# A change to a kernel

A Trainium2 kernel in raw Bass. Each change is traced through the code before it is run; then its result is given, and at the end why.

## The inputs

From the reference program:

~~~python
D_MODEL = 1024
BATCH = 1
SEQ = 256
DEPTH = 1
DEC_BATCH = 8
DEC_SEQ = 1
PAST_LEN = 2048
PAGE_SIZE = 128
GDN_HEADS = 4
GDN_DK = 128
GDN_DV = 128
CONV_WIDTH = 4
GDN_CHUNK = 64
MLA_HEADS = 4
MLA_NOPE = 128
MLA_ROPE = 64
MLA_V = 128
MLA_Q_RANK = 384
MLA_KV_RANK = 256
ROPE_THETA = 10000.0
Q_BLOCK = 128
MLA_SCALE = (MLA_NOPE + MLA_ROPE) ** -0.5
MEM_TOKENS = 256
X_HEADS = 4
X_HEAD_DIM = D_MODEL // X_HEADS
N_EXPERTS = 32
TOP_K = 4
D_FF = D_MODEL
SWIGLU_LIMIT = 7.0
SWIGLU_ALPHA = 1.702
NORM_EPS = 1e-6
GDN_QK_W = GDN_HEADS * GDN_DK
GDN_V_W = GDN_HEADS * GDN_DV
CONV_CH = 2 * GDN_QK_W + GDN_V_W
MLA_OUT_W = MLA_HEADS * MLA_V
MIX_WIDTH = GDN_V_W + MLA_OUT_W
IN_SPLITS = (CONV_CH, GDN_V_W, GDN_HEADS, GDN_HEADS, MLA_Q_RANK, MLA_KV_RANK, MLA_ROPE)
IN_COLS = CONV_CH + GDN_V_W + 2 * GDN_HEADS + MLA_Q_RANK + MLA_KV_RANK + MLA_ROPE
kernel_name = 'hybrid_gdn_mla_xmem_moe_step'
~~~

The reference program's inputs, by name, type and shape:

~~~text
x_prompt: float32 [1, 256, 1024]
x_sample: float32 [8, 1, 1024]
state_gdn: float32 [1, 8, 4, 128, 128]
state_conv: float32 [1, 8, 3, 1536]
cache_latent: float32 [160, 1, 128, 256]
cache_krope: float32 [160, 1, 128, 64]
page_table: int32 [8, 16]
cache_mem_k: float32 [1, 8, 256, 4, 256]
cache_mem_v: float32 [1, 8, 256, 4, 256]
mem_prompt: float32 [1, 256, 1024]
norm_mix: float32 [1, 1024]
w_in: float32 [1, 1024, 2760]
conv_w: float32 [1, 4, 1536]
a_log: float32 [1, 4]
dt_bias: float32 [1, 4]
gdn_norm: float32 [1, 128]
q_norm: float32 [1, 384]
w_uq: float32 [1, 384, 4, 192]
kv_norm: float32 [1, 256]
w_uk: float32 [1, 256, 4, 128]
w_uv: float32 [1, 256, 4, 128]
w_out: float32 [1, 1024, 1024]
norm_x: float32 [1, 1024]
mem_norm: float32 [1, 1024]
w_xq: float32 [1, 1024, 1024]
w_xk: float32 [1, 1024, 1024]
w_xv: float32 [1, 1024, 1024]
w_xo: float32 [1, 1024, 1024]
norm_ffn: float32 [1, 1024]
w_router: float32 [1, 1024, 32]
b_router: float32 [1, 32]
w_e1: float32 [1, 32, 1024, 2048]
b_e1: float32 [1, 32, 2048]
w_e2: float32 [1, 32, 1024, 1024]
b_e2: float32 [1, 32, 1024]
norm_final: float32 [1024]
~~~

## The kernel

This version passes the check below. Parts that the changes do not touch are left out, as marked.

~~~python
from contextlib import ExitStack
import numpy as np
import concourse.bass as bass
from concourse import mybir
F32 = mybir.dt.float32
BF16 = mybir.dt.bfloat16
I32 = mybir.dt.int32
ALU = mybir.AluOpType
ACT = mybir.ActivationFunctionType
AX = mybir.AxisListType.X
P = 128
D = 1024
KD = D // P
SEQ, DEC = 256, 8
TOK = SEQ + DEC
NT = 3
ROWS = (P, P, DEC)
H = 4
CHUNK = 64
CONV = 1536
CB = CONV // P
TAPS = 4
REST = 1224
Z0, B0, A0, CQ0, CKV0, KR0 = 0, 512, 516, 520, 904, 1160
# ... lines 25 to 30 left out
XD = 256
MEM = 256
NE, TOPK = 32, 4
# ... lines 34 to 49 left out
ARENA = 45680
CACHED = (PAST // P) * (KVR + ROPE)
AT_WIN, AT_HEADS, AT_HIST = 0, 22528, 44032
# ... lines 53 to 84 left out
        self.sem, self.n = sem, 0
    def link(self, eng, ins):
        self.n += 1
        ins.then_inc(self.sem, 1)
        eng.wait_ge(self.sem, self.n)
class Arena:
    def __init__(self, tensor, at):
        self.tensor, self.at = tensor, at
    def take(self, shape, dt=F32):
        n = int(np.prod(shape[1:])) * (2 if dt is BF16 else 4) // 4
        ap = self.tensor[0:shape[0], self.at:self.at + n]
        self.at += n
        assert self.at <= self.tensor.shape[1], self.at
        if dt is not F32:
            ap = ap.bitcast(dt)
        if len(shape) > 2:
            names = "abcd"[:len(shape) - 1]
            ap = ap.rearrange(f"p ({' '.join(names)}) -> p {' '.join(names)}", **{k: n for k, n in zip(names, shape[1:])})
        return ap
def rep(ap, shape):
    return ap.unsqueeze(len(ap.shape)).broadcast_to(shape)
# ... lines 106 to 109 left out
def build(nc, x_prompt, x_sample, state_gdn, state_conv, cache_latent, cache_krope, page_table,
# ... lines 111 to 117 left out
    def sem(name, lasting=False):
        s = nc.alloc_semaphore(name)
        if not lasting:
            recent.append(s)
        return s
# ... lines 123 to 132 left out
    arena = keep("arena", [P, ARENA])
    small = keep("small", [P, 64])
    ps = nc.alloc_psum_tensor("ps", [P, 8, 512], F32)
# ... lines 136 to 138 left out
    dve_chain, act_chain, pool_chain = (Chain(sem(n, True)) for n in ("dve_steps", "act_steps", "pool_steps"))
    stored = sem("outputs_stored", True)
    n_stored = [0]
# ... lines 142 to 144 left out
    const_loaded, x_loaded, vec_loaded = sem("const_loaded"), sem("x_loaded", True), sem("vec_loaded")
# ... lines 146 to 178 left out
    def norm_steps(tag, src, tiles, gain_at, ready, ready_at, at, dst=None, kept=None, banks=range(8)):
        squared, varied, rooted, scaled = (sem(f"{tag}_{n}") for n in ("squared", "varied", "rooted", "scaled"))
        turned, emptied = sem(f"{tag}_turned"), sem(f"{tag}_emptied")
# ... lines 182 to 186 left out
        def squares(act):
            act.wait_ge(ready, ready_at)
            for t in tiles:
                act_chain.link(act, nc.scalar.activation(junk[0:ROWS[t], :], src[0:ROWS[t], t, :], ACT.Square,
                                                        accum_out=small[0:ROWS[t], t:t + 1]))
# ... lines 192 to 199 left out
        def scale(dve, i):
            t, place = tiles[i], i % 2 if kept is None else i
# ... lines 202 to 204 left out
        def turn(pe, i):
            r, place = ROWS[tiles[i]], i % 2 if kept is None else i
# ... lines 207 to 222 left out
    def normed_transposed(tag, src, tiles, *rest_of, **named):
        squares, factors, scale, turn, take_out = norm_steps(tag, src, tiles, *rest_of, **named)
# ... lines 225 to 243 left out
    rest = heads.take([P, NT, REST])
    AT_STATES = heads.at
# ... lines 246 to 250 left out
    sig = heads.take([P, CB, TOK])
# ... lines 252 to 360 left out
    AT_SLOTS = 2 * CACHED
    keepers = Arena(arena, AT_STATES)
    st = keepers.take([P, DEC * H, P])
    otok = keepers.take([P, NT, H, P])
# ... lines 365 to 367 left out
    gw = keepers.take([P, 8, NT * H])
# ... lines 369 to 437 left out
    with nc.Block() as block:
# ... lines 439 to 458 left out
        def _(act):
# ... lines 460 to 463 left out
            nc.scalar.copy(small[:, 60:61], small[:, 12:13]).then_inc(ml["squared"], 1)
            act.wait_ge(ml["var"], 1)
            nc.scalar.activation(small[:, 18:24], small[:, 18:24], ACT.Sqrt).then_inc(ml["root"], 1)
            for h in range(H):
                act.wait_ge(ml["proj"], h + 1)
                nc.scalar.copy(qnT[:, h, :], ps[:, h, 0:TOK]).then_inc(ml["proj_moved"], 1)
            for h in range(H):
                act.wait_ge(ml["k_made"], h + 1)
                nc.scalar.copy(knT[:, h, :], ps[:, h, 0:SEQ]).then_inc(ml["k_moved"], 1)
# ... lines 473 to 476 left out
        def _(dve):
# ... lines 478 to 486 left out
            nc.vector.tensor_scalar(small[:, 21:24], small[:, 15:18], 1.0 / KVR, EPS, ALU.mult, ALU.add).then_inc(ml["var"], 1)
            dve.wait_ge(ml["root"], 1)
# ... lines 489 to 498 left out
            nc.vector.tensor_scalar(idx, idxf, float(P // NPAGE), c_(C_SUB, 1), ALU.mult, ALU.add).then_inc(ml["idx"], 1)
            for t in range(NT):
                r = ROWS[t]
                dve.wait_ge(ml["turned"], t + 1)
# ... lines 503 to 519 left out
        def _(pe):
# ... lines 521 to 524 left out
            for t in range(NT):
# ... lines 526 to 531 left out
                pe.transpose(ps[0:ROPE, 2 * t + 1, 2 * P:2 * P + r], kr[0:r, t, :], i).then_inc(ml["turned"], 1)
# ... lines 533 to 560 left out
    ap = {n: sem("att_" + n) for n in ("scored", "max", "exp", "probs", "turned", "pt_ready", "out")}
    with nc.Block() as block:
        @block.tensor
        def _(pe):
# ... lines 565 to 568 left out
            last.then_inc(ap["scored"], 1)
# ... lines 570 to 583 left out
            pe.wait_ge(ap["probs"], 1)
            for h in range(H):
                for j in range(3):
                    last = pe.transpose(ps[:, h, j * P:(j + 1) * P], sc[:, h, j * P:(j + 1) * P], ident)
                last.then_inc(ap["turned"], 1)
# ... lines 589 to 594 left out
        def _(dve):
# ... lines 596 to 602 left out
            dve.wait_ge(ap["scored"], 1)
# ... lines 604 to 615 left out
            dve.wait_ge(ap["exp"], 1)
            link(nc.vector.reciprocal(small[:, 38:46], small[:, 38:46]))
            nc.vector.tensor_tensor(sc[:, :, 0:P], sc[:, :, 0:P], rep(small[:, 38:42], [P, H, P]), ALU.mult)
            nc.vector.tensor_tensor(sc[:, :, P:384], sc[:, :, P:384], rep(small[:, 42:46], [P, H, SEQ]), ALU.mult).then_inc(ap["probs"], 1)
            for h in range(H):
                dve.wait_ge(ap["turned"], h + 1)
# ... lines 622 to 626 left out
        def _(act):
            act.wait_ge(ap["max"], 1)
            for h in range(H):
                for j, (a, b) in enumerate(((0, P), (P, 384))):
                    i = j * H + h
                    act_chain.link(act, nc.scalar.activation(sc[:, h, a:b], sc[:, h, a:b], ACT.Exp, bias=mx[:, i:i + 1], scale=MLA_SCALE,
                                                             accum_out=small[:, 38 + i:39 + i]))
            nc.scalar.copy(small[:, 60:61], small[:, 38:39]).then_inc(ap["exp"], 1)
# ... lines 635 to 640 left out
    sq = Arena(arena, AT_STATES).take([P, 2 * H, TOK])
# ... lines 642 to 648 left out
    with nc.Block() as block:
# ... lines 650 to 659 left out
        def _(act):
            nc.scalar.activation(sq[:, :, :], qkv[:, 0:2 * H, :], ACT.Square).then_inc(g1["squared"], 1)
# ... lines 662 to 667 left out
            nc.scalar.activation(gw[:, 2, :], gw[:, 1, :], ACT.Exp).then_inc(g1["exp"], 1)
            act.wait_ge(g1["plus1"], 1)
            nc.scalar.activation(gw[:, 3, :], gw[:, 2, :], ACT.Ln).then_inc(g1["ln"], 1)
            act.wait_ge(g1["sums"], 1)
            for t in range(2):
                nc.scalar.activation(qTe[:, t].rearrange("p h n -> p (h n)"), ps[:, 1 + t, :], ACT.Exp).then_inc(g1["rows_exp"], 1)
            act.wait_ge(g1["sums_read"], 1)
            nc.scalar.activation(eg[:, :], gsb[:, :], ACT.Exp).then_inc(g1["exp_sums"], 1)
            act.wait_ge(g1["row_min"], 1)
            nc.scalar.activation(decT[:, :, :, :], decT[:, :, :, :], ACT.Exp).then_inc(g1["dec_exp"], 1)
        @block.vector
        def _(dve):
# ... lines 680 to 688 left out
            nc.vector.reciprocal(rk, rk).then_inc(g1["inverted"], 1)
# ... lines 690 to 693 left out
            nc.vector.tensor_tensor(gw[:, 1, :], gw[:, 1, :], gw[:, 0, :], ALU.min).then_inc(g1["neg_abs"], 1)
            dve.wait_ge(g1["exp"], 1)
            nc.vector.tensor_scalar(gw[:, 2, :], gw[:, 2, :], 1.0, None, ALU.add).then_inc(g1["plus1"], 1)
# ... lines 697 to 724 left out
            dve.wait_ge(g1["turned"], 1)
# ... lines 726 to 736 left out
        def _(pe):
# ... lines 738 to 769 left out
            last.then_inc(g1["turned"], 1)
# ... lines 771 to 778 left out
    sa = {n: sem("smla_" + n, True) for n in ("even_turned", "odd_turned", "even_moved", "odd_moved", "scored", "max", "exp",
                                              "p_turned", "pt_moved", "pv_done", "acc_moved")}
    def sampled_pe(pe, k):
# ... lines 782 to 795 left out
        def score():
# ... lines 797 to 799 left out
            if sm_ == 0 and sb > 0:
                pe.wait_ge(sa["exp"], sb)
# ... lines 802 to 808 left out
            last.then_inc(sa["scored"], 1)
# ... lines 810 to 817 left out
        if b > 0 and m == 1:
            pe.wait_ge(sa["exp"], b)
# ... lines 820 to 833 left out
    def sampled_dve(dve, k):
        b, m = k // 4, k % 4
        if b > 0 and m == 1:
            dve.wait_ge(sa["scored"], 4 * b)
            dve_chain.link(dve, nc.vector.tensor_reduce(lmax[:, b - 1:b], ps[:, 7, :], AX, ALU.max))
            nc.vector.tensor_scalar(nmax[:, b - 1:b], lmax[:, b - 1:b], -MLA_SCALE, None, ALU.mult).then_inc(sa["max"], 1)
        for p in range(2 if b < DEC else 0):
            dve.wait_ge(sa["odd_turned"], 2 * k + p + 1)
            if k >= 2:
                dve.wait_ge(sa["scored"], k - 1)
# ... lines 844 to 847 left out
    def sampled_act(act, k):
        b, m = k // 4, k % 4
        def even(p):
            act.wait_ge(sa["even_turned"], 2 * k + p + 1)
            if k >= 2:
                act.wait_ge(sa["scored"], k - 1)
            nc.scalar.copy(KT[:, k % 2, p, 0:3 * P], ps[:, 5, 0:3 * P]).then_inc(sa["even_moved"], 1)
        if b < DEC:
            even(0)
        if b > 0 and m == 1:
# ... lines 858 to 860 left out
            nc.scalar.activation(Pb[:, :], ps[:, 7, :], ACT.Exp, bias=nmax[:, b - 1:b], scale=MLA_SCALE,
                                 accum_out=lsum[:, b - 1:b]).then_inc(sa["exp"], 1)
        if b < DEC:
            even(1)
        if b > 0 and m == 3:
            act.wait_ge(sa["pv_done"], b)
            nc.scalar.copy(acc[:, b - 1, :], ps[:, 4, 0:KVR]).then_inc(sa["acc_moved"], 1)
# ... lines 868 to 891 left out
    with nc.Block() as block:
# ... lines 893 to 922 left out
        def _(act):
            for m in range(1, LEVELS):
                for t in range(2):
# ... lines 926 to 928 left out
                    nc.scalar.copy(Y[:, t], ps[:, t, :].rearrange("p (h n) -> p h n", h=H)).then_inc(y_moved, 1)
# ... lines 930 to 969 left out
    with nc.Block() as block:
# ... lines 971 to 979 left out
        def _(dve):
            for i in range(NC):
# ... lines 982 to 991 left out
                for h in range(H):
# ... lines 993 to 996 left out
                    else:
                        last = nc.vector.scalar_tensor_tensor(S[:, h, :], S[:, h, :], eg[:, a:a + 1], made, ALU.mult, ALU.add)
# ... lines 999 to 1001 left out
            for t in range(2):
                dve.wait_ge(o_made, t + 1)
                dve_chain.link(dve, nc.vector.tensor_copy(otok[:, t], ps[:, t, :].rearrange("p (h n) -> p h n", h=H)))
                rows = slice(CHUNK if t == 0 else 0, P)
                nc.vector.tensor_tensor(otok[rows, t], otok[rows, t], ps[rows, 2 + t, :].rearrange("p (h n) -> p h n", h=H), ALU.add)
        @block.tensor
        def _(pe):
# ... lines 1009 to 1025 left out
                    sampled_pe(pe, k)
            pe.wait_ge(s_ready, NC)
            for t in range(2):
# ... lines 1029 to 1036 stand in the diff
            sp.wait_ge(sm["updated"], H)
# ... lines 1038 to 1043 stand in the diff
        def _(pool):
            for k in range(STEP_HEAD, STEP_REST):
                sampled_pool(pool, k)
        @block.vector
        def _(dve):
            link = lambda ins: dve_chain.link(dve, ins)
            q_s, k_s, v_s = (qkv[:, i * H:(i + 1) * H, SEQ:TOK] for i in range(3))
            egs = eg[:, G_SMP:G_SMP + 32].rearrange("p (h b) -> p h b", h=H)
# ... lines 1052 to 1057 stand in the diff
            link(nc.vector.tensor_tensor(dT[:, :, :], sqk[:, :, :, 1], egs, ALU.mult))
            link(nc.vector.tensor_tensor(dT[:, :, :], v_s, dT[:, :, :], ALU.subtract))
            link(nc.vector.tensor_tensor(dT[:, :, :], dT[:, :, :], bs, ALU.mult))
            link(nc.vector.tensor_tensor(pr[:, :, :], dT[:, :, :], ps[:, 0, 64:96].rearrange("p (h b) -> p h b", h=H), ALU.mult))
            link(nc.vector.tensor_tensor(oT[:, :, :], sqk[:, :, :, 0], egs, ALU.mult))
            nc.vector.tensor_tensor(oT[:, :, :], oT[:, :, :], pr[:, :, :], ALU.add).then_inc(sm["delta"], 1)
            sampled_dve(dve, STEP_HEAD + 1)
            dve.wait_ge(sm["turned"], 1)
            nc.vector.tensor_copy(kts[:, :, :], ps[0:DEC, 1, :].rearrange("p (h n) -> p h n", h=H))
            link(nc.vector.tensor_copy(dts[:, :, :], ps[0:DEC, 2, :].rearrange("p (h n) -> p h n", h=H)))
            nc.vector.tensor_copy(otok[0:DEC, 2], ps[0:DEC, 3, :].rearrange("p (h n) -> p h n", h=H))
            for h in range(H):
                nc.vector.tensor_tensor(delta[:, h], rep1(dts[:, h, :], [DEC, DEC, P]), rep(c_(C_ID, DEC, DEC), [DEC, DEC, P]), ALU.mult).then_inc(sm["blocks"], 1)
            for h in range(H):
                dve.wait_ge(sm["outer"], h + 1)
                for b in range(DEC):
                    s = st[:, b * H + h, :]
                    last = nc.vector.scalar_tensor_tensor(s, s, eg[:, G_SMP + 8 * h + b:G_SMP + 8 * h + b + 1],
                                                          ps[:, 2 * (h % 2) + b // 4, (b % 4) * P:(b % 4 + 1) * P], ALU.mult, ALU.add)
# ... lines 1077 to 1080 left out
        def _(pe):
# ... lines 1082 to 1094 left out
            last.then_inc(sm["turned"], 1)
            sampled_pe(pe, STEP_HEAD + 1)
            for h in range(H):
                pe.wait_ge(sm["blocks"], h + 1)
                if h >= 2:
                    pe.wait_ge(sm["updated"], h - 1)
                for j in range(2):
                    last = pe.matmul(ps[:, 2 * (h % 2) + j, :], kts[:, h, :], delta[:, h, 4 * j:4 * j + 4, :], start=True, stop=True)
# ... lines 1103 to 1119 stand in the diff
            sp.dma_start(wout, w_out[0].rearrange("(k p) n -> p k n", p=P)).then_inc(wout_loaded, 16)
            sp.wait_ge(sa["pv_done"], DEC)
            sp.dma_start(memt, mem_prompt[0].rearrange("(t p) d -> p t d", p=P)).then_inc(mem_loaded, 16)
            sp.dma_start(wk, w_xk[0].rearrange("(k p) n -> p k n", p=P)).then_inc(wkv_loaded, 16)
        @block.gpsimd
        def _(pool):
            for k in range(STEP_REST, STEPS):
# ... lines 1127 to 1133 stand in the diff
                sampled_act(act, k)
# ... lines 1135 to 1146 stand in the diff
            for t in range(NT):
                dve.wait_ge(gn["turned"], t + 1)
                nc.vector.tensor_scalar(yT[:, 0:H, cols(t)], ps[:, t, :].rearrange("p (h n) -> p h n", h=H)[:, :, 0:ROWS[t]],
# ... lines 1150 to 1153 left out
        def _(pe):
            pe.wait_ge(gn["ready"], 1)
            for t in range(NT):
                for h in range(H):
                    r = ROWS[t]
                    last = pe.transpose(ps[:, t, h * P:h * P + r], otok[0:r, t, h, :], c_(C_ID, r, r))
                last.then_inc(gn["turned"], 1)
            for k in range(STEP_REST, STEPS):
                sampled_pe(pe, k)
    jn = {n: sem("join_" + n) for n in ("turned", "max", "exp", "coef", "coef_turned", "ready", "summed", "out_ready", "out")}
    with nc.Block() as block:
        place = Arena(arena, AT_HEADS)
        m8 = place.take([DEC, 4, 32])
        l8 = place.take([DEC, 4, 32])
        own, top, tot, tmp8 = (place.take([DEC, H]) for _ in range(4))
        coef8 = place.take([DEC, 4, 32])
        part = place.take([DEC, 4, H])
        ownm = place.take([DEC, DEC, H])
        csel = place.take([P, DEC, H])
        oLT = place.take([P, 2, DEC, H])
        @block.sync
        def _(sp):
            sp.wait_ge(jn["summed"], 1)
            sp.dma_start(res[:, 0:2, :], x_prompt[0].rearrange("(t p) d -> p t d", p=P)).then_inc(x_loaded, 16)
            sp.dma_start(res[0:DEC, 2, :], x_sample[:, 0, :]).then_inc(x_loaded, 16)
            sp.wait_ge(stored, n_stored[0])
        @block.tensor
        def _(pe):
            pe.transpose(ps[0:DEC, 0, 0:P], lmax, ident)
            pe.transpose(ps[0:DEC, 0, P:2 * P], lsum, ident).then_inc(jn["turned"], 1)
# ... lines 1184 to 1189 left out
            pe.wait_ge(jn["ready"], 1)
# ... lines 1191 to 1201 left out
        def _(act):
            act.wait_ge(jn["max"], 1)
            nc.scalar.activation(part, part, ACT.Exp, scale=MLA_SCALE)
            nc.scalar.activation(own, own, ACT.Exp, scale=MLA_SCALE).then_inc(jn["exp"], 1)
        @block.vector
        def _(dve):
            link = lambda ins: dve_chain.link(dve, ins)
            link(nc.vector.tensor_reduce(own, snew.rearrange("p b h -> p h b"), AX, ALU.add))
            nc.vector.memset(coef8, 0.0)
            dve.wait_ge(jn["turned"], 1)
            nc.vector.tensor_copy(m8.rearrange("p i n -> p (i n)"), ps[0:DEC, 0, 0:P])
            link(nc.vector.tensor_copy(l8.rearrange("p i n -> p (i n)"), ps[0:DEC, 0, P:2 * P]))
            link(nc.vector.tensor_reduce(top, m8[:, :, 0:H].rearrange("p i h -> p h i"), AX, ALU.max))
# ... lines 1215 to 1217 left out
            dve.wait_ge(jn["exp"], 1)
            link(nc.vector.tensor_tensor(l8[:, :, 0:H], l8[:, :, 0:H], part, ALU.mult))
            link(nc.vector.tensor_reduce(tot, l8[:, :, 0:H].rearrange("p i h -> p h i"), AX, ALU.add))
            link(nc.vector.tensor_tensor(tot, tot, own, ALU.add))
            link(nc.vector.reciprocal(tot, tot))
            link(nc.vector.tensor_tensor(own, own, tot, ALU.mult))
            nc.vector.tensor_tensor(coef8[:, :, 0:H], part, rep1(tot, [DEC, 4, H]), ALU.mult)
            nc.vector.tensor_tensor(ownm, rep1(own, [DEC, DEC, H]), rep(c_(C_ID, DEC, DEC), [DEC, DEC, H]), ALU.mult).then_inc(jn["coef"], 1)
            dve.wait_ge(jn["coef_turned"], 1)
            link(nc.vector.tensor_copy(csel, rep(ps[:, 1, 0:DEC], [P, DEC, H])))
            link(nc.vector.tensor_copy(oLT, ps[:, 2, 0:64].rearrange("p (k b h) -> p k b h", k=2, b=DEC)))
            nc.vector.tensor_tensor(csel, csel, rep1(c_(C_HEAD, H), [P, DEC, H]), ALU.mult).then_inc(jn["ready"], 1)
            dve.wait_ge(jn["summed"], 1)
            nc.vector.tensor_tensor(oLT, oLT, ps[:, 3, 0:64].rearrange("p (k b h) -> p k b h", k=2, b=DEC), ALU.add).then_inc(jn["out_ready"], 1)
# ... lines 1232 to 1234 left out
    def add_projection(tag, src, w, loaded, at, beside_sync, beside_vector, beside_vector_1=None, beside_tensor=None, beside_scalar=None):
        made = sem(f"{tag}_made")
        with nc.Block() as block:
            @block.sync
            def _(sp):
                beside_sync(sp)
            @block.scalar
            def _(act):
                if beside_scalar:
                    beside_scalar(act)
# ... lines 1245 to 1251 stand in the diff
                            last = pe.matmul(ps[0:ROWS[t], 2 * t + n, :], src[:, k, cols(t)], w[:, k, n * 512:(n + 1) * 512],
                                             start=(k == 0), stop=(k == KD - 1))
                        last.then_inc(made, 1)
                    if t == 0 and beside_tensor:
                        beside_tensor(pe)
                for k in range(KD):
                    for j in range(4):
                        last = pe.matmul(ps[32 * j:32 * j + DEC, 4, 0:D // 4], src[:, k, cols(2)], w[:, k, j * D // 4:(j + 1) * D // 4],
                                         start=(k == 0), stop=(k == KD - 1), tile_position=(0, 32 * j))
                last.then_inc(made, 1)
# ... lines 1262 to 1267 stand in the diff
                        r = res[0:ROWS[t], t, n * 512:(n + 1) * 512]
                        nc.vector.tensor_tensor(r, r, ps[0:ROWS[t], 2 * t + n, :], ALU.add)
                    if t == 0 and beside_vector_1:
                        beside_vector_1(dve)
                dve.wait_ge(made, 5)
                for j in range(4):
                    r = res[0:DEC, 2, j * D // 4:(j + 1) * D // 4]
# ... lines 1275 to 1281 stand in the diff
        factors(dve)
        scale(dve, 0)
        scale(dve, 1)
# ... lines 1285 to 1290 left out
    add_projection("mix_out", yT, wout, wout_loaded, 16, load_cross_weights, scale_memory, take_out_memory, turn_memory, squares)
    mk = Arena(arena, AT_QX).take([P, 2, D])
    mkT = Arena(arena, AT_MKT).take([P, KD, MEM])
    mv = Arena(arena, AT_MV).take([P, 2, D])
    qxT = Arena(arena, AT_QX).take([P, KD, TOK])
    oxT = xnT
    G = 4
    Kx = Arena(arena, AT_WK).take([P, G, 2, D])
    Vx = Arena(arena, AT_WV).take([P, G, 2, D])
# ... lines 1300 to 1305 stand in the diff
        def _(sp):
            sp.wait_ge(kv_moved, 8)
            store(sp, memk_prompt[0, 0].rearrange("(t p) h n -> p t (h n)", p=P), mk)
            store(sp, memv_prompt[0, 0].rearrange("(t p) h n -> p t (h n)", p=P), mv)
# ... lines 1310 to 1316 stand in the diff
            i = 0
            for w in range(2):
# ... lines 1319 to 1339 left out
        def _(dve):
            factors(dve)
            scale(dve, 0)
            for i in range(8):
# ... lines 1344 to 1346 left out
                if i < NT - 1:
                    scale(dve, i + 1)
# ... lines 1349 to 1355 left out
    ring = [arena[:, at:at + 2048] for at in AT_RING]
# ... lines 1357 to 1369 left out
    after_wxq = Arena(arena, AT_WXQ)
    scx = after_wxq.take([P, 8, MEM])
    pTx = after_wxq.take([P, H, 2, SEQ])
    X_SCALE = XD ** -0.5
    cx = {n: sem("cross_" + n) for n in ("q_made", "q_moved", "scored", "max", "exp", "probs", "turned", "pt_ready", "out", "out_moved")}
# ... lines 1375 to 1386 stand in the diff
                for k in range(KD):
                    last = pe.matmul(ps[:, c % 4, 0:TOK], wxq[:, k, c * P:(c + 1) * P], xnT[:, k, :], start=(k == 0), stop=(k == KD - 1))
                last.then_inc(cx["q_made"], 1)
            pe.wait_ge(cx["q_moved"], KD)
            for h in range(H):
# ... lines 1392 to 1400 stand in the diff
                last.then_inc(cx["turned"], 1)
            for k in range(KD):
                pe.wait_ge(cx["pt_ready"], k // 2 + 1)
                if k >= 4:
                    pe.wait_ge(cx["out_moved"], k - 3)
                for s in range(2):
                    last = pe.matmul(ps[:, 4 + k % 4, 0:SEQ], mv[:, s, k * P:(k + 1) * P], pTx[:, k // 2, s, :], start=(s == 0), stop=(s == 1))
# ... lines 1408 to 1430 stand in the diff
            for k in range(KD):
                dve.wait_ge(cx["out"], k + 1)
                nc.vector.tensor_copy(oxT[:, k, 0:SEQ], ps[:, 4 + k % 4, 0:SEQ]).then_inc(cx["out_moved"], 1)
    after_wxq = Arena(arena, AT_WXQ)
    KTx = after_wxq.take([P, 2, KD, MEM])
    qpad = after_wxq.take([P, KD, DEC, 32])
    pS = after_wxq.take([P, MEM])
    pST = after_wxq.take([P, 2, P])
    oS = after_wxq.take([P, D])
    sx = {n: sem("scross_" + n) for n in ("q_ready", "turned", "moved_act", "moved_dve", "scored", "max", "exp", "probs", "p_turned", "pt_ready",
                                          "out", "o_moved", "o_turned", "o_done")}
    with nc.Block() as block:
        @block.sync
        def _(sp):
            for n in (2, 3):
                fill(sp, n, 0)
            for b in range(G):
                sp.wait_ge(sx["scored"], b + 1)
# ... lines 1449 to 1451 left out
            for b in range(G):
                sp.wait_ge(sx["scored"], G + b + 1)
# ... lines 1454 to 1458 left out
        def _(pe):
            pe.wait_ge(sx["q_ready"], 1)
            for g in range(2):
                for b in range(G):
                    n = g * G + b
                    pe.wait_ge(kx_loaded[b], 16 * (g + 1))
                    for s in range(2):
# ... lines 1466 to 1473 left out
                        last.then_inc(sx["turned"], 1)
# ... lines 1475 to 1479 left out
                    last.then_inc(sx["scored"], 1)
                pe.wait_ge(sx["probs"], g + 1)
# ... lines 1482 to 1497 left out
        def _(act):
            for g in range(2):
                for m in range(2 * G * g, 2 * G * (g + 1)):
                    act.wait_ge(sx["turned"], m + 1)
                    n = m // 2
                    if n >= 2:
                        act.wait_ge(sx["scored"], n - 1)
                    nc.scalar.copy(KTx[:, n % 2, 0:4, (m % 2) * P:(m % 2 + 1) * P], ps[:, 2 * (m % 2), :].rearrange("p (k n) -> p k n", k=4)).then_inc(sx["moved_act"], 1)
                act.wait_ge(sx["max"], g + 1)
                nc.scalar.activation(pS[:, :], ps[:, 4, 0:MEM], ACT.Exp, bias=small[:, 46:47], scale=X_SCALE, accum_out=small[:, 47:48]).then_inc(sx["exp"], 1)
                act.wait_ge(sx["out"], g + 1)
                nc.scalar.copy(oS.rearrange("p (a n) -> p a n", a=2), ps[:, 6:8, :]).then_inc(sx["o_moved"], 1)
        @block.vector
        def _(dve):
# ... lines 1512 to 1516 left out
            for g in range(2):
                for m in range(2 * G * g, 2 * G * (g + 1)):
                    dve.wait_ge(sx["turned"], m + 1)
                    n = m // 2
                    if n >= 2:
                        dve.wait_ge(sx["scored"], n - 1)
                    nc.vector.tensor_copy(KTx[:, n % 2, 4:8, (m % 2) * P:(m % 2 + 1) * P], ps[:, 2 * (m % 2) + 1, :].rearrange("p (k n) -> p k n", k=4)).then_inc(sx["moved_dve"], 1)
                dve.wait_ge(sx["scored"], G * (g + 1))
                link(nc.vector.tensor_reduce(small[:, 46:47], ps[:, 4, 0:MEM], AX, ALU.max))
                nc.vector.tensor_scalar(small[:, 46:47], small[:, 46:47], -X_SCALE, None, ALU.mult).then_inc(sx["max"], 1)
                dve.wait_ge(sx["exp"], g + 1)
                link(nc.vector.reciprocal(small[:, 48:49], small[:, 47:48]))
                nc.vector.tensor_scalar(pS[:, :], pS[:, :], small[:, 48:49], None, ALU.mult).then_inc(sx["probs"], 1)
# ... lines 1530 to 1532 left out
                for h in range(H):
                    src = ps[:, 2 + h // 2, :].rearrange("p (k b n) -> p k b n", k=4, b=G)[:, 2 * (h % 2):2 * (h % 2) + 2, :, h]
                    last = nc.vector.tensor_copy(oxT[:, 2 * h:2 * h + 2, SEQ + g * G:SEQ + (g + 1) * G], src)
                last.then_inc(sx["o_done"], 1)
    early_moe = Arena(arena, AT_WXQ)
# ... lines 1538 to 1541 left out
    AT_MOE = early_moe.at
    bias = early_moe.take([NE, 3 * D])
    part = early_moe.take([NE, 3 * D], BF16)
    assert early_moe.at <= AT_WXO
    mo = {n: sem("moe_" + n, n.endswith("loaded")) for n in ("r_loaded", "b_loaded", "pick_loaded", "logits", "top", "exp", "sel", "pos", "rounds")}
    def load_router(sp):
        sp.dma_start(bias[:, 0:2 * D], b_e1[0]).then_inc(mo["b_loaded"], 16)
        sp.dma_start(bias[:, 2 * D:3 * D], b_e2[0]).then_inc(mo["b_loaded"], 16)
# ... lines 1550 to 1552 left out
    def split_biases(dve):
        dve.wait_ge(mo["b_loaded"], 32)
        for i in range(3):
            dve_chain.link(dve, nc.vector.tensor_copy(b1[i * NE:(i + 1) * NE, :], bias[:, :]))
# ... lines 1557 to 1563 stand in the diff
    LR = late_moe.take([P, NT, NE + 8])
    top = late_moe.take([P, NT, 8])
    sel = late_moe.take([P, NT, NE])
# ... lines 1567 to 1571 left out
    normed_transposed("ffn", res, (0, 1, 2), V_FFN, x_loaded, 64, late_moe.at, kept=xh)
    with nc.Block() as block:
# ... lines 1574 to 1590 left out
        def _(act):
            act.wait_ge(mo["top"], NT)
            for t in range(NT):
                r = ROWS[t]
                last = nc.scalar.activation(gate[0:r, t, :], LG[0:r, t, 0:NE], ACT.Exp, bias=cnt[0:r, t:t + 1])
            last.then_inc(mo["exp"], 1)
        @block.vector
        def _(dve):
# ... lines 1599 to 1613 left out
            dve.wait_ge(mo["exp"], 1)
# ... lines 1615 to 1634 left out
    PAIRS = NE // 2
# ... lines 1636 to 1644 left out
    lp = {n: sem("pair_" + n) for n in ("picked", "gathered", "xe_ready", "gt_turned", "gt_ready", "glu", "clipped", "joined", "sig", "act", "a_turned",
# ... lines 1646 to 1655 left out
    with nc.Block() as block:
# ... lines 1657 to 1760 left out
        def _(act):
            def pair(it):
                act.wait_ge(lp["gt_turned"], it + 1)
                nc.scalar.copy(gT[:, 0:2, :], ps[:, 4, 0:2 * P].rearrange("p (t n) -> p t n", t=2))
                nc.scalar.copy(gT[:, 2, 0:DEC], ps[:, 4, 2 * P:2 * P + DEC]).then_inc(lp["gt_ready"], 1)
                act.wait_ge(lp["glu"], it + 1)
                nc.scalar.activation(sg[:, :], glu[:, :], ACT.Sigmoid, scale=1.702).then_inc(lp["sig"], 1)
                act.wait_ge(lp["a_turned"], it + 1)
                nc.scalar.copy(aT[:, 0:4, :].rearrange("p k n -> p (k n)"), ps[:, 6, :]).then_inc(lp["a_act"], 1)
                wait_y(act, it)
                nc.scalar.copy(ye[:, 0:512], ps[:, 4, :]).then_inc(lp["y_act"], 1)
# ... lines 1772 to 1775 left out
        def _(dve):
            def tables(done):
                for x in range(2):
                    for t in range(NT):
                        q = ROWS[t]
                        io = c_(C_IOTA, SLOTS, q)
                        if type(done) is int:
                            place, mine = slice(x, x + 1), slice(x, x + 1)
                        else:
                            place, mine = bass.ds(done * 2 + x, 1), bass.ds((done % PAIRS) * 2 + x, 1)
# ... lines 1786 to 1794 left out
            def activation(it):
                wait_hidden(dve, it)
                hid = ps[:, 0:4, :].rearrange("p c (n j) -> p c n j", j=2)
                nc.vector.tensor_scalar(glu[:, :].rearrange("p (c n) -> p c n", c=4), hid[:, :, :, 0], 7.0, None, ALU.min).then_inc(lp["glu"], 1)
                nc.vector.tensor_scalar(lin[:, :].rearrange("p (c n) -> p c n", c=4), hid[:, :, :, 1], 7.0, -7.0, ALU.min, ALU.max).then_inc(lp["clipped"], 1)
                dve.wait_ge(lp["clipped"], it + 1)
                nc.vector.scalar_tensor_tensor(lin[:, :], lin[:, :], 1.0, glu[:, :], ALU.add, ALU.mult).then_inc(lp["joined"], 1)
                dve.wait_ge(lp["joined"], it + 1)
                dve.wait_ge(lp["sig"], it + 1)
                nc.vector.tensor_tensor(lin[:, :], lin[:, :], sg[:, :], ALU.mult).then_inc(lp["act"], 1)
            def add_outputs(it):
# ... lines 1806 to 1809 left out
                for t in range(NT):
                    for c in range(2):
# ... lines 1812 to 1814 left out
                        nc.vector.tensor_tensor(a, a, ps[0:ROWS[t], COMBINE_BANKS[i], :], ALU.add).then_inc(lp["added"], 1)
# ... lines 1816 to 1829 left out
    fn = {n: sem("final_" + n) for n in ("gain", "sq", "var", "root", "done")}
    with nc.Block() as block:
        place = Arena(arena, AT_MOE)
        nf, junk = place.take([P, D]), place.take([P, D])
        @block.sync
        def _(sp):
# ... lines 1836 to 1842 left out
            sp.wait_ge(stored, n_stored[0])
        @block.scalar
        def _(act):
            for t in range(NT):
                act_chain.link(act, nc.scalar.activation(junk[0:ROWS[t], :], res[0:ROWS[t], t, :], ACT.Square, accum_out=small[0:ROWS[t], t:t + 1]))
            nc.scalar.copy(small[:, 3:4], small[:, 3:4]).then_inc(fn["sq"], 1)
            act.wait_ge(fn["var"], 1)
            nc.scalar.activation(small[:, 4:7], small[:, 4:7], ACT.Sqrt).then_inc(fn["root"], 1)
        @block.vector
        def _(dve):
            dve.wait_ge(fn["sq"], 1)
            nc.vector.tensor_scalar(small[:, 4:7], small[:, 0:3], 1.0 / D, EPS, ALU.mult, ALU.add).then_inc(fn["var"], 1)
            dve.wait_ge(fn["root"], 1)
# ... lines 1856 to 1879 left out
~~~

## The check

Each version is built for the chip and then run in the instruction-level simulator with its race detector on. The run must end, and the outputs must be finite and agree with the reference within bounds. A version can fail by a data race, a semaphore race, a deadlock, NaN or inf, wrong values, a read of memory that it has not written, or a refusal by the build. The simulator fills memory that was never written with NaN and refuses most reads of bytes that still belong to an earlier tile.

## Change 1, to the kernel above

~~~diff
--- before.py
+++ after.py
@@ -1029,8 +1029,21 @@
                 for h in range(H):
                     last = pe.matmul(ps[:, t, h * P:(h + 1) * P], iT[:, t, h, :], vnew[:, t, h, :], start=True, stop=True)
                 last.then_inc(o_made, 1)
+    gn = {n: sem("gnorm_" + n) for n in ("sig", "var", "root", "ready", "turned")}
+    def gate_and_squares(dve, tiles, osq, sig):
+        link = lambda ins: dve_chain.link(dve, ins)
+        a, n = tiles[0], len(tiles)
+        o = otok[:, a:a + n].rearrange("p t h n -> p (t h) n")
+        z = rest[:, a:a + n, Z0:Z0 + H * P]
+        link(nc.vector.tensor_tensor(osq, o, o, ALU.mult))
+        link(nc.vector.tensor_reduce(gw[:, 0, H * a:H * (a + n)], osq, AX, ALU.add))
+        dve.wait_ge(gn["sig"], 1 + (a > 0))
+        link(nc.vector.tensor_tensor(sig, sig, z, ALU.mult))
+        link(nc.vector.tensor_tensor(o, o, sig.rearrange("p t (h n) -> p (t h) n", n=P), ALU.mult))
     sm = {n: sem("smp_" + n) for n in ("prod", "seen", "delta", "turned", "blocks", "outer", "updated", "o_ready", "moved")}
     with nc.Block() as block:
+        place = Arena(arena, AT_SLOTS)
+        osq01, sig01 = place.take([P, 2 * H, P]), place.take([P, 2, H * P])
         @block.sync
         def _(sp):
             store(sp, gdn_prompt[0, 0].rearrange("h k v -> k h v"), S[:, :, :])
@@ -1038,6 +1051,7 @@
             store(sp, gdn_sample[0].rearrange("b h k v -> k (b h) v"), st[:, :, :])
         @block.scalar
         def _(act):
+            nc.scalar.activation(sig01, rest[:, 0:2, Z0:Z0 + H * P], ACT.Sigmoid).then_inc(gn["sig"], 1)
             for k in range(STEP_HEAD, STEP_REST):
                 sampled_act(act, k)
         @block.gpsimd
@@ -1052,6 +1066,7 @@
             bs = gsb[:, G_BSMP:G_BSMP + 32].rearrange("p (h b) -> p h b", h=H)
             nc.vector.memset(otok[:, 2], 0.0)
             nc.vector.tensor_tensor(pr[:, :, :], q_s, k_s, ALU.mult).then_inc(sm["prod"], 1)
+            gate_and_squares(dve, (0, 1), osq01, sig01)
             sampled_dve(dve, STEP_HEAD)
             dve.wait_ge(sm["seen"], 1)
             sqk = ps[:, 0, 0:64].rearrange("p (h b j) -> p h b j", h=H, j=2)
@@ -1103,17 +1118,16 @@
                 last.then_inc(sm["outer"], 1)
                 for k in head_steps(h):
                     sampled_pe(pe, k)
-    gn = {n: sem("gnorm_" + n) for n in ("sig", "sq", "var", "root", "ready", "turned")}
     AT_WK, AT_MEMT, AT_MV, AT_WOUT, AT_WV, AT_WXQ, AT_WXO = 0, 8192, 10240, 12288, 20480, 28672, 36864
     AT_QX, AT_MKT = AT_WOUT + 3 * D, AT_WOUT + 3 * D + KD * TOK
     weight = lambda at: Arena(arena, at).take([P, KD, D])
     wk, wv, wout, wxq, wxo = (weight(at) for at in (AT_WK, AT_WV, AT_WOUT, AT_WXQ, AT_WXO))
     memt = Arena(arena, AT_MEMT).take([P, 2, D])
-    mem_loaded, wkv_loaded, wout_loaded, wx_loaded = (sem(n, True) for n in ("mem_loaded", "wkv_loaded", "wout_loaded", "wx_loaded"))
+    mem_loaded, wkv_loaded, wout_loaded, wxq_loaded, wxo_loaded = (
+        sem(n, True) for n in ("mem_loaded", "wkv_loaded", "wout_loaded", "wxq_loaded", "wxo_loaded"))
     with nc.Block() as block:
         place = Arena(arena, AT_HEADS)
-        osq = place.take([P, NT * H, P])
-        sig = place.take([P, NT, H * P])
+        osq, sig = place.take([P, H, P]), place.take([P, 1, H * P])
         o3 = otok[:, :, :, :].rearrange("p t h n -> p (t h) n")
         @block.sync
         def _(sp):
@@ -1127,7 +1141,7 @@
                 sampled_pool(pool, k)
         @block.scalar
         def _(act):
-            nc.scalar.activation(sig[:, :, :], rest[:, :, Z0:Z0 + H * P], ACT.Sigmoid).then_inc(gn["sig"], 1)
+            nc.scalar.activation(sig, rest[:, 2:3, Z0:Z0 + H * P], ACT.Sigmoid).then_inc(gn["sig"], 1)
             act.wait_ge(gn["var"], 1)
             nc.scalar.activation(gw[:, 1, :], gw[:, 1, :], ACT.Sqrt).then_inc(gn["root"], 1)
             for k in range(STEP_REST, STEPS):
@@ -1135,12 +1149,8 @@
         @block.vector
         def _(dve):
             link = lambda ins: dve_chain.link(dve, ins)
-            link(nc.vector.tensor_tensor(osq, o3, o3, ALU.mult))
-            link(nc.vector.tensor_reduce(gw[:, 0, :], osq, AX, ALU.add))
+            gate_and_squares(dve, (2,), osq, sig)
             nc.vector.tensor_scalar(gw[:, 1, :], gw[:, 0, :], 1.0 / P, EPS, ALU.mult, ALU.add).then_inc(gn["var"], 1)
-            dve.wait_ge(gn["sig"], 1)
-            link(nc.vector.tensor_tensor(sig[:, :, :], sig[:, :, :], rest[:, :, Z0:Z0 + H * P], ALU.mult))
-            link(nc.vector.tensor_tensor(o3, o3, sig[:, :, :].rearrange("p t (h n) -> p (t h) n", n=P), ALU.mult))
             dve.wait_ge(gn["root"], 1)
             link(nc.vector.reciprocal(gw[:, 1, :], gw[:, 1, :]))
             nc.vector.tensor_tensor(o3, o3, rep(gw[:, 1, :], [P, NT * H, P]), ALU.mult).then_inc(gn["ready"], 1)
@@ -1245,7 +1255,6 @@
             @block.tensor
             def _(pe):
                 pe.wait_ge(loaded, at)
-                pe.wait_ge(x_loaded, 64)
                 for t in range(2):
                     for n in range(2):
                         for k in range(KD):
@@ -1262,6 +1271,7 @@
             @block.vector
             def _(dve):
                 beside_vector(dve)
+                dve.wait_ge(x_loaded, 64)
                 for t in range(2):
                     for n in range(2):
                         dve.wait_ge(made, 2 * t + n + 1)
@@ -1275,7 +1285,7 @@
                     nc.vector.tensor_tensor(r, r, ps[32 * j:32 * j + DEC, 4, 0:D // 4], ALU.add)
     def load_cross_weights(sp):
         sp.dma_start(wv, w_xv[0].rearrange("(k p) n -> p k n", p=P)).then_inc(wkv_loaded, 16)
-        sp.dma_start(wxq, w_xq[0].rearrange("(k p) n -> p k n", p=P)).then_inc(wx_loaded, 16)
+        sp.dma_start(wxq, w_xq[0].rearrange("(k p) n -> p k n", p=P)).then_inc(wxq_loaded, 16)
     memT = Arena(arena, AT_WXO).take([P, KD, MEM])
     squares, factors, scale, turn, take_out = norm_steps("mem", memt, (0, 1), V_MEM, mem_loaded, 16, AT_WXO + KD * MEM, dst=memT, banks=(5, 6))
     def scale_memory(dve):
@@ -1300,6 +1310,7 @@
     kx_loaded = [sem(f"xkey{b}_loaded") for b in range(G)]
     vx_loaded = sem("xvalue_loaded")
     squares, factors, scale, turn, take_out = norm_steps("x", res, (0, 1, 2), V_X, x_loaded, 64, AT_WOUT, banks=(6, 7))
+    keys_stored = [0]
     kv_made, kv_moved, mk_turned = sem("kv_made"), sem("kv_moved"), sem("mk_turned")
     with nc.Block() as block:
         @block.sync
@@ -1310,7 +1321,7 @@
             for b in range(G):
                 sp.dma_start(Kx[:, b], cache_mem_k[0, b].rearrange("(s p) h n -> p s (h n)", p=P)).then_inc(kx_loaded[b], 16)
             sp.dma_start(Vx, cache_mem_v[0, 0:G].rearrange("b (s p) h n -> p b s (h n)", p=P)).then_inc(vx_loaded, 16)
-            sp.wait_ge(stored, n_stored[0])
+            keys_stored[0] = n_stored[0]
         @block.tensor
         def _(pe):
             pe.wait_ge(wkv_loaded, 32)
@@ -1375,12 +1386,12 @@
     with nc.Block() as block:
         @block.sync
         def _(sp):
-            sp.dma_start(wxo, w_xo[0].rearrange("(k p) n -> p k n", p=P)).then_inc(wx_loaded, 16)
+            sp.dma_start(wxo, w_xo[0].rearrange("(k p) n -> p k n", p=P)).then_inc(wxo_loaded, 16)
             for n in range(2):
                 fill(sp, n, 0)
         @block.tensor
         def _(pe):
-            pe.wait_ge(wx_loaded, 16)
+            pe.wait_ge(wxq_loaded, 16)
             for c in range(KD):
                 if c >= 4:
                     pe.wait_ge(cx["q_moved"], c - 3)
@@ -1392,9 +1403,9 @@
                 for q in range(2):
                     for k in range(2):
                         last = pe.matmul(ps[:, 4 + h, q * MEM:(q + 1) * MEM], qxT[:, 2 * h + k, q * P:(q + 1) * P], mkT[:, 2 * h + k, :], start=(k == 0), stop=(k == 1))
-            last.then_inc(cx["scored"], 1)
-            pe.wait_ge(cx["probs"], 1)
-            for h in range(H):
+                last.then_inc(cx["scored"], 1)
+            for h in range(H):
+                pe.wait_ge(cx["probs"], h + 1)
                 for q in range(2):
                     for s in range(2):
                         last = pe.transpose(ps[:, h, s * SEQ + q * P:s * SEQ + (q + 1) * P], scx[:, 2 * h + q, s * P:(s + 1) * P], ident)
@@ -1408,23 +1419,32 @@
                 last.then_inc(cx["out"], 1)
         @block.scalar
         def _(act):
+            act.wait_ge(stored, keys_stored[0])
             for c in range(KD):
                 act.wait_ge(cx["q_made"], c + 1)
                 nc.scalar.copy(qxT[:, c, :], ps[:, c % 4, 0:TOK]).then_inc(cx["q_moved"], 1)
-            act.wait_ge(cx["max"], 1)
-            for i in range(8):
-                act_chain.link(act, nc.scalar.activation(scx[:, i, :], ps[:, 4 + i // 2, (i % 2) * MEM:(i % 2 + 1) * MEM], ACT.Exp,
-                                                         bias=small[:, 30 + i:31 + i], scale=X_SCALE, accum_out=small[:, 38 + i:39 + i]))
-            nc.scalar.copy(small[:, 60:61], small[:, 38:39]).then_inc(cx["exp"], 1)
+            for h in range(H):
+                act.wait_ge(cx["max"], h + 1)
+                for i in (2 * h, 2 * h + 1):
+                    last = nc.scalar.activation(scx[:, i, :], ps[:, 4 + h, (i % 2) * MEM:(i % 2 + 1) * MEM], ACT.Exp,
+                                                bias=small[:, 30 + i:31 + i], scale=X_SCALE, accum_out=small[:, 38 + i:39 + i])
+                last.then_inc(cx["exp"], 1)
         @block.vector
         def _(dve):
             link = lambda ins: dve_chain.link(dve, ins)
-            dve.wait_ge(cx["scored"], 1)
-            link(nc.vector.tensor_reduce(small[:, 30:38], ps[:, 4:8, :].rearrange("p h (q n) -> p (h q) n", q=2), AX, ALU.max))
-            nc.vector.tensor_scalar(small[:, 30:38], small[:, 30:38], -X_SCALE, None, ALU.mult).then_inc(cx["max"], 1)
-            dve.wait_ge(cx["exp"], 1)
-            link(nc.vector.reciprocal(small[:, 38:46], small[:, 38:46]))
-            nc.vector.tensor_tensor(scx, scx, rep(small[:, 38:46], [P, 8, MEM]), ALU.mult).then_inc(cx["probs"], 1)
+            def negative_max(h):
+                dve.wait_ge(cx["scored"], h + 1)
+                m = small[:, 30 + 2 * h:32 + 2 * h]
+                link(nc.vector.tensor_reduce(m, ps[:, 4 + h, :].rearrange("p (q n) -> p q n", q=2), AX, ALU.max))
+                nc.vector.tensor_scalar(m, m, -X_SCALE, None, ALU.mult).then_inc(cx["max"], 1)
+            negative_max(0)
+            for h in range(H):
+                if h + 1 < H:
+                    negative_max(h + 1)
+                dve.wait_ge(cx["exp"], h + 1)
+                total = small[:, 38 + 2 * h:40 + 2 * h]
+                link(nc.vector.reciprocal(total, total))
+                nc.vector.tensor_tensor(scx[:, 2 * h:2 * h + 2, :], scx[:, 2 * h:2 * h + 2, :], rep(total, [P, 2, MEM]), ALU.mult).then_inc(cx["probs"], 1)
             for h in range(H):
                 dve.wait_ge(cx["turned"], h + 1)
                 nc.vector.tensor_copy(pTx[:, h, :, :].rearrange("p s n -> p (s n)"), ps[:, h, :]).then_inc(cx["pt_ready"], 1)
@@ -1557,7 +1577,7 @@
             if i < 2:
                 dve_chain.link(dve, nc.vector.tensor_copy(part[:, :], bias[:, :]))
                 dve_chain.link(dve, nc.vector.tensor_tensor(bias[:, :], bias[:, :], part[:, :], ALU.subtract))
-    add_projection("cross_out", oxT, wxo, wx_loaded, 32, load_router, split_biases)
+    add_projection("cross_out", oxT, wxo, wxo_loaded, 16, load_router, split_biases)
     late_moe = Arena(arena, AT_MOE)
     xh = late_moe.take([P, NT, D])
     LG = late_moe.take([P, NT, NE + 8])
~~~

### Trace

1. Hunks in order.
 - Before the sm block: `gn` is created early, without "sq". `gate_and_squares` is added; it touches `otok`, `rest`, `gw[:, 0]`, gn["sig"].
 - sm block: `osq01`, `sig01` at `AT_SLOTS`. ACT gets a sigmoid first and DVE gets a gate call after `pr`.
 - Before the gn block: `wx_loaded` becomes `wxq_loaded` and `wxo_loaded`. The gn block's `osq`, `sig` shrink to one tile.
 - gn block: sigmoid over tile 2 only; the DVE gate is replaced by a call with `(2,)`.
 - `add_projection`: the `x_loaded` wait moves from PE to DVE.
 - `load_cross_weights`: increments `wxq_loaded`.
 - kv block: SP's wait on `stored` becomes a recorded count; ACT of the cross block waits for it.
 - Cross block: new weight semaphores; scored, max, exp, probs go per head over banks 4..7, `small` 30..45 and `scx`.
 - `cross_out`: waits `wxo_loaded` at 16.

2. `gn` semaphores now live across two blocks. Could a clear of non-lasting semaphores fall between? The text from the `gn = ...` line through the sm block header is printed. The sm block's end, `sampled_pe(pe, k)`, is followed directly by the `AT_WK` line and the gn block. No clear is called there. ACT brings sig to 1 in the sm block and to 2 in the gn block. `1 + (a > 0)` is 1 for a=0 and 2 for a=2, so both waits match.

3. Shapes for tiles (0,1): a=0, n=2. o is [P,8,128], osq01 [P,8,128], z [P,2,512], sig01 [P,2,512], and the sum goes to `gw[:, 0, 0:8]`. For (2,): o [P,4,128], osq [P,4,128], z [P,1,512], sum to `gw[:, 0, 8:12]`. `Arena.take` with [P,1,512] uses names a, b and is fine. All operands are SBUF fp32, at most two inputs per VectorE op, all starting at partition 0.

4. Is the arithmetic order kept? The square reads `otok` before the gate multiplies it in place, and the sum reads `osq`; each is linked, so the DVE order is held by a wait. In the gn block `var` reads all 12 columns: 0..7 came from the earlier block, 8..11 from the linked reduce just before. Then `o3` is multiplied by the reciprocal roots for all 12. The result equals sum of squares, gate, scale, as before.

5. Is `otok[:, 0:2]` final when the sm block gates it? The last writer is DVE in the preceding block: `nc.vector.tensor_tensor(otok[rows, t], ...)`, without an increment. The Block boundary stands between, and another DVE op, the linked one for `osq`, comes only after the memset and the `pr` product. The same boundary is what carries `S` to SP's store. In the sm block the printed DVE writes to `otok` outside the gate touch only tile 2: the memset and the copy into `otok[0:DEC, 2]`. The first gate does not read tile 2, which is still to be filled. The second gate runs in the next block. No order is lost.

6. Space at `AT_SLOTS`: CACHED = 16*320 = 5120, so AT_SLOTS = 10240. osq01 takes 1024 words (10240..11264), sig01 1024 (11264..12288). The cached pages of two slots lie below 10240 and `AT_HEADS` is 22528, so neither those pages nor `rest` and `qkv` taken from the heads arena are overlapped. `wout` starts at 12288 and is loaded only in the next block; that is adjacent, not overlapping. What else lies at 10240..12288 in the sm block is defined in lines left out. That place stays open; no printed line shows an overlap.

7. First sigmoid: `sig01` is written by ACT with no wait. Its source `rest` is from an earlier block. It increments sig and then `sampled_act` follows. DVE waits for sig inside the gate after incrementing prod, so PE can proceed to "seen". ACT's sigmoid waits on nobody, so no cycle forms. In the gn block ACT runs the tile 2 sigmoid before waiting for var; DVE waits sig 2 before var. Closed.

8. gn block scratch: osq and sig now end at 22528+1024 = 23552; the old ones ended at 25600. The new range is a subset, written in the same block by the same engines. Rows of tile 2 beyond 8: `otok[:, 2]` is memset in full, and the old sigmoid already read all of `rest[:, 2]`, so the read set is unchanged.

9. `x_loaded` moved. Does PE touch `res`? Its matmuls read `src` and `w` and write PSUM. `res` is first touched at `r = res[...]` on DVE, now after `dve.wait_ge(x_loaded, 64)`. `scale_memory` before it handles the memory tiles, not the projection's `res`. The 64 includes the join block's two DMAs of 16; they depend on jn["summed"], already passed. PE's `turn_memory` needs DVE's scale, which comes before the DVE wait. No cycle.

10. Weights: `wxq` is one DMA, 16, waited by cross PE. `wxo` is one DMA, 16, waited by `cross_out`. Splitting removes a shared count; the two increments cannot be confused.

11. Stores: `mk` at AT_QX = 15360..17408, `mv` at 10240..12288. Who overwrites them next? `qxT` is 15360..17472, written only by ACT, which first waits `stored >= keys_stored[0]`. That count is set after both `store` calls, when the kv block is emitted, before the cross block's ACT code reads it. It equals all stores so far, and the cross block issues none, so no other increment can meet it. `mv` is read, not written, in the cross block. `wxo` fills 36864..45056, clear of both. Ring addresses are left out, but slots 0 and 1 are filled while `mv` and `qxT` are live anyway. Slots 2 and 3 are filled in the next block, after ACT's wait. Closed.

12. PE in the cross block: scored reaches 1,2,3,4 as banks 4,5,6,7 fill; PE waits for nothing between. DVE: negative_max(0), then at h=0 negative_max(1) (scored 2), wait exp 1; h=1: negative_max(2), exp 2; h=3: no further max, exp 4. ACT h waits max h+1, which DVE gives one head ahead. Every wait has an earlier supplier, so no deadlock.

13. Bank conflicts: DVE reads bank 4+h and its `max` increment follows the linked reduce, so ACT reads bank 4+h afterwards. Meanwhile DVE reads bank 5+h and PE writes still later banks; a bank is read only after its scored count. Transposes go to banks 0..3, freed by `q_moved` KD. Value matmul k=1 writes bank 5 with only `pt_ready` 1: could ACT still read head 1's scores? PE has already passed probs 4 in the transpose loop, and probs h follows exp h. Closed.

14. ACT's two activations carry an increment only on the last. The Trainium skill says ScalarE is strict FIFO and engine-attached updates fire on completion. The outputs, columns 38+2h and 39+2h and two `scx` slices, are distinct. The accumulator output is covered by an increment on the activation itself, as the sampled cross block reads column 47 right after its `exp`. Old links between activations ordered nothing that the new code consumes out of order.

15. `total` is [P,2] and `rep` gives [P,2,256]; the reciprocal is linked before the multiply. ACT writes head h+1's slices of `scx` while DVE multiplies head h's; the slices are disjoint. `scx` overlays `wxq`, but its first write follows scored 1, after all query matmuls in PE order.

16. Weighing: no printed line leads to a fault. The riskiest new access is the pair `osq01`, `sig01` at 10240..12288, bounded by the cached pages below and untouched by `wout` above, but with part of the layout unseen. In the cross block the riskiest is bank reuse, closed by `pe.wait_ge(cx["probs"], h + 1)`. The forecast is that the version passes.

Verdict before the run: it passes the check (chance of passing: 80 in 100).

### Result

The version passed the check.

## Why change 1 passed

A near version failed with a semaphore race:

~~~text
SemaphoreRace: PE (I-4010) waits for semaphore $175 wx_loaded >= 16, which can be met by SP (I-3655) (incremented it to 16) and also by SP (I-4004) (incremented it to 32): on hardware the wait may pass after either.
~~~

From that version to this one:

~~~diff
--- before.py
+++ after.py
@@ -1124,5 +1124,6 @@
     wk, wv, wout, wxq, wxo = (weight(at) for at in (AT_WK, AT_WV, AT_WOUT, AT_WXQ, AT_WXO))
     memt = Arena(arena, AT_MEMT).take([P, 2, D])
-    mem_loaded, wkv_loaded, wout_loaded, wx_loaded = (sem(n, True) for n in ("mem_loaded", "wkv_loaded", "wout_loaded", "wx_loaded"))
+    mem_loaded, wkv_loaded, wout_loaded, wxq_loaded, wxo_loaded = (
+        sem(n, True) for n in ("mem_loaded", "wkv_loaded", "wout_loaded", "wxq_loaded", "wxo_loaded"))
     with nc.Block() as block:
         place = Arena(arena, AT_HEADS)
@@ -1285,5 +1286,5 @@
     def load_cross_weights(sp):
         sp.dma_start(wv, w_xv[0].rearrange("(k p) n -> p k n", p=P)).then_inc(wkv_loaded, 16)
-        sp.dma_start(wxq, w_xq[0].rearrange("(k p) n -> p k n", p=P)).then_inc(wx_loaded, 16)
+        sp.dma_start(wxq, w_xq[0].rearrange("(k p) n -> p k n", p=P)).then_inc(wxq_loaded, 16)
     memT = Arena(arena, AT_WXO).take([P, KD, MEM])
     squares, factors, scale, turn, take_out = norm_steps("mem", memt, (0, 1), V_MEM, mem_loaded, 16, AT_WXO + KD * MEM, dst=memT, banks=(5, 6))
@@ -1386,10 +1387,10 @@
         @block.sync
         def _(sp):
-            sp.dma_start(wxo, w_xo[0].rearrange("(k p) n -> p k n", p=P)).then_inc(wx_loaded, 16)
+            sp.dma_start(wxo, w_xo[0].rearrange("(k p) n -> p k n", p=P)).then_inc(wxo_loaded, 16)
             for n in range(2):
                 fill(sp, n, 0)
         @block.tensor
         def _(pe):
-            pe.wait_ge(wx_loaded, 16)
+            pe.wait_ge(wxq_loaded, 16)
             for c in range(KD):
                 if c >= 4:
@@ -1577,5 +1578,5 @@
                 dve_chain.link(dve, nc.vector.tensor_copy(part[:, :], bias[:, :]))
                 dve_chain.link(dve, nc.vector.tensor_tensor(bias[:, :], bias[:, :], part[:, :], ALU.subtract))
-    add_projection("cross_out", oxT, wxo, wx_loaded, 32, load_router, split_biases)
+    add_projection("cross_out", oxT, wxo, wxo_loaded, 16, load_router, split_biases)
     late_moe = Arena(arena, AT_MOE)
     xh = late_moe.take([P, NT, D])
~~~

The rule comes from the message: an increment that a wait does not count, but that can help meet it in place of one that it counts, must be ordered after the wait or after the increments that the wait counts. The easiest break is the weight loads. This change drops `sp.wait_ge(stored, n_stored[0])` from SP at the end of the memory-key block and gives the wait to ACT as `act.wait_ge(stored, keys_stored[0])`. SP can then issue the `wxo` load while the `wxq` load is unfinished.

The near version kept one `wx_loaded` for both, with PE at `pe.wait_ge(wx_loaded, 16)`. The checker named SP (I-3655) and SP (I-4004) as increments that could each meet that wait. The differing lines give each load its own semaphore: PE waits `wxq_loaded` at 16, `cross_out` waits `wxo_loaded` at 16.

The kernel before the change shared `wx_loaded` too. What protected it was likely SP's removed `stored` wait: the key and value stores are issued after the `wxq` load. The Trainium skill's DMA page says a semaphore write lands only after every earlier write of its SDMA engine. The same page warns that two DMAs in flight on one semaphore can fill a count before the first has landed, so the near version would be unsafe on a chip as well; that was not run.

The trace in hindsight. The forecast was right. Step 10 decided it: splitting `wx_loaded` means "the two increments cannot be confused". It did not connect the split with the SP wait that step 11 follows to ACT; that removal is likely what made the split necessary. The recounted numbers hold: 10240 to 12288 for the new scratch, 23552 against 25600, `mk` 15360 to 17408, `qxT` to 17472.

Steps 5 and 11 lean on Block boundaries ordering engines. Step 6 left other users of 10240 to 12288 open, and step 11's ring addresses are in lines left out. The pass settles these for the simulator only.

To carry over. When a change removes a wait from the engine that issues DMAs, check every semaphore shared by loads before and after that point: a wait at the first load's count needs the second load's increment ordered after the first load's or after the wait itself, or a semaphore of its own.
